# A change to a kernel

A Trainium2 kernel in Tile. Each change is traced through the code before it is run; then its result is given, and at the end why.

## The reference

~~~python
import jax, jax.numpy as jnp
from jax import lax
import numpy as np
D_MODEL = 1024
BATCH = 1
SEQ = 1024
DEPTH = 1
GRID_W = 64
HEAD_DIM = 64
D_MIX = D_MODEL
A_HEADS = 8
A_KV_HEADS = 2
B_HEADS = 8
A_WIDTH = A_HEADS * HEAD_DIM
A_KV_WIDTH = A_KV_HEADS * HEAD_DIM
B_WIDTH = B_HEADS * HEAD_DIM
SPLITS = (A_WIDTH, A_KV_WIDTH, A_KV_WIDTH, A_WIDTH, B_WIDTH, B_WIDTH, B_WIDTH, B_WIDTH)
D_IN = sum(SPLITS)
Q_BLOCK = 128
AXIS_DIM = HEAD_DIM // 2
ROPE_PAIRS = AXIS_DIM // 2
ROPE_THETA = 10000.0
NA_KH = 8
NA_KW = 16
NA_COL_BLOCK = 16
NA_BAND = NA_COL_BLOCK + NA_KW
EPS = 1e-6
kernel_name = "hymba_gqa_axialrope_natten_encoder"
def _rmsnorm(x, gain):
    x32 = x.astype(jnp.float32)
    y = x32 * lax.rsqrt(jnp.mean(x32 * x32, axis=-1, keepdims=True) + EPS)
    return (y * gain.astype(jnp.float32)).astype(x.dtype)
def _axial_rope_tables(seq, dtype):
    t = jnp.arange(seq, dtype=jnp.int32)
    row = (t // GRID_W).astype(jnp.float32)
    col = (t % GRID_W).astype(jnp.float32)
    inv = ROPE_THETA ** (-jnp.arange(ROPE_PAIRS, dtype=jnp.float32) * (2.0 / AXIS_DIM))
    ang_r = row[:, None] * inv[None, :]
    ang_c = col[:, None] * inv[None, :]
    ang = jnp.concatenate([ang_r, ang_r, ang_c, ang_c], axis=-1)
    return jnp.cos(ang)[:, None, :].astype(dtype), jnp.sin(ang)[:, None, :].astype(dtype)
def _rotate_half_axial(x):
    shp = x.shape
    xr = x.reshape(shp[:-1] + (2, 2, ROPE_PAIRS))
    x1 = xr[..., 0, :]
    x2 = xr[..., 1, :]
    return jnp.stack([-x2, x1], axis=-2).reshape(shp)
def _gqa_blocked(q, k, v):
    b, s, h, d = q.shape
    hk = k.shape[2]
    g = h // hk
    nb = s // Q_BLOCK
    qb = q.reshape(b, nb, Q_BLOCK, hk, g, d).transpose(1, 0, 2, 3, 4, 5)
    scale = d ** -0.5
    def block(qi):
        sc = jnp.einsum('bqkgd,bskd->bkgqs', qi, k).astype(jnp.float32) * scale
        p = jax.nn.softmax(sc, axis=-1).astype(v.dtype)
        return jnp.einsum('bkgqs,bskd->bqkgd', p, v)
    o = lax.map(block, qb)
    return o.transpose(1, 0, 2, 3, 4, 5).reshape(b, s, h * d)
def _neighbourhood_attn(q, k, v, rpb):
    b, s, h, d = q.shape
    rows = s // GRID_W
    kh = min(NA_KH, rows)
    n_cb = GRID_W // NA_COL_BLOCK
    qg = q.reshape(b, rows, GRID_W, h, d)
    kg = k.reshape(b, rows, GRID_W, h, d)
    vg = v.reshape(b, rows, GRID_W, h, d)
    c = np.arange(GRID_W)
    col_start = np.clip(c - NA_KW // 2, 0, GRID_W - NA_KW)
    band_start = np.clip(np.arange(n_cb) * NA_COL_BLOCK - NA_KW // 2, 0, GRID_W - NA_BAND)
    band_cols = band_start[:, None] + np.arange(NA_BAND)[None, :]
    qc = c.reshape(n_cb, NA_COL_BLOCK)
    qcs = col_start.reshape(n_cb, NA_COL_BLOCK)
    kc = band_cols[:, None, :]
    col_valid = (kc >= qcs[..., None]) & (kc < qcs[..., None] + NA_KW)
    col_idx = np.clip(kc - qc[..., None] + (NA_KW - 1), 0, 2 * NA_KW - 2)
    rpb_col = rpb[:, :, col_idx]
    mask = jnp.asarray(col_valid[:, :, None, :])
    scale = d ** -0.5
    def row_block(args):
        r, q_row = args
        r0 = jnp.clip(r - kh // 2, 0, rows - kh)
        k_rows = lax.dynamic_slice_in_dim(kg, r0, kh, axis=1)
        v_rows = lax.dynamic_slice_in_dim(vg, r0, kh, axis=1)
        k_band = jnp.take(k_rows, band_cols, axis=2)
        v_band = jnp.take(v_rows, band_cols, axis=2)
        qb = q_row.reshape(b, n_cb, NA_COL_BLOCK, h, d)
        sc = jnp.einsum('bjqhd,bkjchd->bhjqkc', qb, k_band).astype(jnp.float32) * scale
        row_idx = r0 + jnp.arange(kh) - r + (NA_KH - 1)
        bias = rpb_col[:, row_idx].transpose(0, 2, 3, 1, 4)
        sc = jnp.where(mask, sc + bias.astype(jnp.float32), -jnp.inf)
        p = jax.nn.softmax(sc, axis=(-2, -1)).astype(v.dtype)
        o = jnp.einsum('bhjqkc,bkjchd->bjqhd', p, v_band)
        return o.reshape(b, GRID_W, h * d)
    o = lax.map(row_block, (jnp.arange(rows), qg.transpose(1, 0, 2, 3, 4)))
    return o.transpose(1, 0, 2, 3).reshape(b, s, h * d)
def setup_inputs(seed: int = 0) -> dict:
    key = jax.random.key(seed)
    ks = jax.random.split(key, 9)
    x = jax.random.normal(ks[0], (BATCH, SEQ, D_MODEL), jnp.float32)
    norm_gain = 1.0 + 0.02 * jax.random.normal(ks[1], (DEPTH, D_MODEL), jnp.float32)
    w_in = jax.random.normal(ks[2], (DEPTH, D_MODEL, D_IN), jnp.float32) * D_MODEL ** -0.5
    q_norm_a = 1.0 + 0.02 * jax.random.normal(ks[3], (DEPTH, HEAD_DIM), jnp.float32)
    k_norm_a = 1.0 + 0.02 * jax.random.normal(ks[4], (DEPTH, HEAD_DIM), jnp.float32)
    na_rpb = 0.02 * jax.random.normal(ks[5], (DEPTH, B_HEADS, 2 * NA_KH - 1, 2 * NA_KW - 1), jnp.float32)
    w_out = jax.random.normal(ks[6], (DEPTH, D_MIX, D_MODEL), jnp.float32) * D_MIX ** -0.5
    final_norm_gain = 1.0 + 0.02 * jax.random.normal(ks[7], (D_MODEL,), jnp.float32)
    return {"x": x, "norm_gain": norm_gain, "w_in": w_in, "q_norm_a": q_norm_a,
            "k_norm_a": k_norm_a, "na_rpb": na_rpb, "w_out": w_out,
            "final_norm_gain": final_norm_gain}
def reference(x, norm_gain, w_in, q_norm_a, k_norm_a, na_rpb, w_out, final_norm_gain):
    b, s, _ = x.shape
    cos, sin = _axial_rope_tables(s, x.dtype)
    split_at = [int(v) for v in np.cumsum(SPLITS)[:-1]]
    for l in range(DEPTH):
        h = _rmsnorm(x, norm_gain[l])
        proj = h @ w_in[l]
        q_a, k_a, v_a, g_a, q_b, k_b, v_b, g_b = jnp.split(proj, split_at, axis=-1)
        q_a = _rmsnorm(q_a.reshape(b, s, A_HEADS, HEAD_DIM), q_norm_a[l])
        k_a = _rmsnorm(k_a.reshape(b, s, A_KV_HEADS, HEAD_DIM), k_norm_a[l])
        q_a = q_a * cos + _rotate_half_axial(q_a) * sin
        k_a = k_a * cos + _rotate_half_axial(k_a) * sin
        v_a = v_a.reshape(b, s, A_KV_HEADS, HEAD_DIM)
        o_a = _gqa_blocked(q_a, k_a, v_a) * jax.nn.silu(g_a)
        o_b = _neighbourhood_attn(q_b.reshape(b, s, B_HEADS, HEAD_DIM),
                                  k_b.reshape(b, s, B_HEADS, HEAD_DIM),
                                  v_b.reshape(b, s, B_HEADS, HEAD_DIM), na_rpb[l])
        o_b = o_b * jax.nn.silu(g_b)
        mixed = jnp.concatenate([o_a, o_b], axis=-1)
        x = x + mixed @ w_out[l]
    return _rmsnorm(x, final_norm_gain)
_drawn_inputs = setup_inputs
def setup_inputs(seed=0):
    import zlib
    import numpy as np
    out = dict(_drawn_inputs(seed))
    spreads = {}
    factors = {'norm_gain': 8.0,
     'q_norm_a': 8.0,
     'k_norm_a': 8.0,
     'na_rpb': 34.614,
     'final_norm_gain': 8.194}
    for name, (base, spread) in spreads.items():
        noise = np.random.default_rng([zlib.crc32(name.encode()), seed]).standard_normal(out[name].shape)
        drawn = base * np.exp(spread * noise) if base else spread * noise
        out[name] = __import__('jax').numpy.asarray(drawn.astype(out[name].dtype))
    for name, factor in factors.items():
        out[name] = (out[name] * factor).astype(out[name].dtype)
    return out
~~~

## The kernel

This version passes the check below. Parts that the changes do not touch are left out, as marked.

~~~python
from contextlib import ExitStack
import numpy as np
import concourse.bass as bass
import concourse.tile as tile
from concourse import mybir
from concourse._compat import with_exitstack
F32 = mybir.dt.float32
F16 = mybir.dt.float16
BF16 = mybir.dt.bfloat16
AF = mybir.ActivationFunctionType
OP = mybir.AluOpType
AX = mybir.AxisListType
PSUM = bass.MemoryType.PSUM
P = 128
KC = 8
NU = 8
GC = 256
NH = 8
D = 64
NX = 4
BASE_A, BASE_B = (1.8, 2.6, 2.9), (0.8, 0.9, 1.0)
HAND = 6
SKEW_A, SKEW_B = 5, 5
FILL_A = [(4, 5.0), (7, 4.2)]
FILL_A_END = 3.6
CHUNKS_A = 264
FILL_B = []
FILL_B_END = 2.4
MORE = 40
SPLIT_AT = (8, 16, 24, 32, 40, 48, 56)
X2_BEHIND = {0: (0, 1), 1: (2,), 2: (3,), 3: (4,), 4: (5,), 5: (6,), 6: (7,)}
PREP = {2: 4, 3: 0, 4: 2}
NEG = -1.0e38
EPS = 1e-6
LN_P = 14.0 * float(np.log(2.0))
AREA, MIX = 34816, 51328
RING, VB1 = 5, 24576
SLOTS = {"both": (16384, 2048, 4), "qc": (24576, 2048, 2), "stg1": (28672, 2048, 3), "stg": (18432, 2048, 3),
         "t": (0, 1536, 5), "ptb": (7680, 1536, 5), "ob": (15360, 1024, 1), "th": (16384, 16512, 2), "tha": (32896, 2048, 1), "y": (16384, 2048, 1),
         "p32": (AREA + 14464, 1536, 2)}
ORDER = (0, 7, 1, 2, 3, 4, 5, 6)
KVA, QA, QB, KB, VB, GATE, GB = 0, 1, 3, 5, 7, 9, 11
ROW0 = [min(max(r - 4, 0), 8) for r in range(16)]
class Flow:
    def __init__(self):
        self.slot = 0
        self.due = {}
        self.queue = []
        self.credit = 0.0
        self.jobs = []
        self.base = None
        self.budget = {}
        self.left = {}
    def at(self, delay, pos, fn, *a):
        self.due.setdefault((self.slot + delay, pos), []).append((fn, a))
    def job(self, eng, cost, fn, *a, delay=1, late=1, key=None):
        self.jobs.append((late, self.slot + delay, self.number(), eng, cost, fn, a, key))
    def need(self, key, done):
        while not done():
            j = min((j for j in self.jobs if j[7] == key), key=lambda j: j[2])
            self.jobs.remove(j)
            self.left[j[3]] = self.left.get(j[3], 0.0) - j[4]
            j[5](*j[6])
    def number(self):
        self.count = getattr(self, "count", 0) + 1
        return self.count
    def urgent(self):
        for j in sorted((j for j in self.jobs if j[0] == 0), key=lambda j: j[2]):
            self.jobs.remove(j)
            j[5](*j[6])
    def work(self, eng):
        b = self.budget.get(eng)
        self.left[eng] = 1e9 if b is None else min(self.left.get(eng, 0.0), 0.5 * b) + b
        while True:
            due = sorted(j for j in self.jobs if j[3] == eng and j[1] <= self.slot and (j[0] == 0 or j[4] / 2 < self.left[eng]))
            if not due:
                return
            j = due[0]
            self.jobs.remove(j)
            self.left[eng] -= j[4]
            j[5](*j[6])
    def run(self, pos):
        for fn, a in self.due.pop((self.slot, pos), []):
            fn(*a)
    def add(self, *gens):
        self.queue += gens
    def fill(self, n):
        self.credit += n
        while self.credit >= 1.0 and self.queue:
            try:
                next(self.queue[0])
                self.credit -= 1.0
            except StopIteration:
                self.queue.pop(0)
        if not self.queue:
            self.credit = 0.0
    def step(self, n, first=None, second=None, last=None):
        if self.base:
            us = self.base[0] + 0.654 * n
            self.budget = {"act": us - self.base[1], "dve": us - self.base[2]}
        self.run("pre")
        self.work("act")
        if first:
            first()
        if second:
            second()
        self.run("mid")
        self.work("dve")
        self.run("post")
        self.fill(n)
        if last:
            last()
        self.run("end")
        self.slot += 1
@with_exitstack
def kernel_body(ctx: ExitStack, tc: tile.TileContext, x: bass.AP, w: bass.AP, wo: bass.AP,
# ... lines 117 to 120 left out
    one = ctx.enter_context(tc.tile_pool(name="one", bufs=1))
    wraw = ctx.enter_context(tc.tile_pool(name="wraw", bufs=2))
    whl = ctx.enter_context(tc.tile_pool(name="whl", bufs=2))
    tiny = ctx.enter_context(tc.tile_pool(name="tiny", bufs=8))
    ps_s = ctx.enter_context(tc.tile_pool(name="ps_s", bufs=2, space=PSUM))
    ps_v = ctx.enter_context(tc.tile_pool(name="ps_v", bufs=2, space=PSUM))
    ps_p = ctx.enter_context(tc.tile_pool(name="ps_p", bufs=2, space=PSUM))
    ctx.enter_context(tc.manual_schedule(engines={pe.engine}))
    fl = Flow()
    at, job = fl.at, fl.job
    def dap(t, off, ap):
        return bass.AP(tensor=t.tensor, offset=t.offset + off, ap=ap)
    def rows_of(t, u, width, off, n):
        return dap(t, 8 * u * width + off, [[64 * width, 16], [width, 8], [1, n]])
    ar = one.tile([P, 16928], F32, name="ar")
    rq = one.tile([P, 9, 512], F32, name="rq").rearrange("p a b -> p (a b)")
    def carve(store, off, shape, dt):
        n = 4 if dt == F32 else 2
        t = store[:, off // 4:off // 4 + int(np.prod(shape)) * n // 4]
        t = t if n == 4 else t.bitcast(dt)
        if len(shape) == 1:
            return t
        names = "abcdef"[:len(shape)]
        return t.rearrange(f"p ({' '.join(names)}) -> p {' '.join(names)}", **dict(zip(names, shape)))
    def area(off, shape, dt):
        return carve(ar, off + 16384, shape, dt)
    turn = {}
    def slot(kind, shape, dt):
        off, size, n = SLOTS[kind]
        k = turn[kind] = turn.get(kind, -1) + 1
        off += k % n * size
        return area(off, shape[1:], dt) if off < AREA else carve(rq, off - AREA, shape[1:], dt)
    def w4(i, shape, dt, name):
        return carve(ar, i * 4096, shape[1:], dt)
    def r6(i, shape, dt, name):
        if i >= 2:
            return carve(rq, (i - 2) * 6144, shape[1:], dt)
        return one.tile(shape, dt, tag=f"r{i}", name=name)
    def tn(name, n=1, tag="t"):
        return tiny.tile([P, n], F32, tag=tag, name=name)
    raw, wp, late, x2 = {}, {}, {}, {}
    def load_w(g):
        raw[g] = wraw.tile([P, KC, GC], F32, tag="raw", name=f"raw{g}")
        if g in gate:
            pool.tensor_copy(raw[g][:, 0, :1], xr[gate[g]][:, 1:])
        pool.dma_start(raw[g], w[g] if g < 13 else wo[g - 13])
        if g >= 3:
            squares(g, 4)
    xts, gate = [], {}
    ones = area(0, [P], F32)[:1]
    grow = one.tile([P, 1024], F32, tag="gain", name="gain_i")[:1]
    gain = ps_s.tile([P, 1024], F32, tag="s", name="gain_p")
    dve.memset(ones, 1.0)
    mh = one.tile([P, NU], F32, name="mh")
    pool.memset(mh, -0.5)
    qkg = one.tile([P, 4, D], F32, name="qkg")
    def load_x(u):
        xts.append(w4(u % NX, [P, 1024], F32, f"x{u}"))
        (act if u == 0 else sp).dma_start(xts[u], rows_of(x, u, 1024, 0, 1024))
# ... lines 180 to 184 left out
    raw[0] = wraw.tile([P, KC, GC], F32, tag="raw", name="raw0")
# ... lines 186 to 188 left out
    raw[1] = wraw.tile([P, KC, GC], F32, tag="raw", name="raw1")
    def load_w1(*cs):
        for i in cs:
            sp.dma_start(raw[1][:, 2 * i:2 * i + 2], w[1, :, 2 * i:2 * i + 2])
    load_w1(*range(2))
    sm = one.tile([P, 96], F32, name="sm")
    S_, RC, EC = 0, 17, 34
    GX, GXI, GQ, GK, SCA = 51, 52, 53, 54, 55
    SCB, NSB, FB, VF = 56, 58, 60, 62
    G2 = 70
    NSA, SHA = 80, 81
    def col(i, n=1):
        return sm[:, i:i + n]
    def scale_gain():
        dve.tensor_reduce(out=col(GXI), in_=gain, axis=AX.X, op=OP.max, apply_absolute_value=True)
        dve.tensor_scalar(col(GXI), col(GXI), 1e-30, 2.0 ** -10, op0=OP.max, op1=OP.mult)
        dve.reciprocal(col(GX), col(GXI))
    tabs = one.tile([P, 4, NU, D], F32, tag="klo", name="tabs")
    def tables_in():
        sp.dma_start(qkg, dap(qk_gain, 0, [[0, P], [D, 4], [1, D]]))
        for k in range(2):
            sp.dma_start(tabs[:, k], rope[k])
# ... lines 211 to 214 left out
        dve.tensor_tensor(col(SCA), col(GQ), col(GK), op=OP.mult)
        dve.tensor_scalar(col(SCA), col(SCA), 0.125, None, op0=OP.mult)
# ... lines 217 to 223 left out
    def scale_tab(k):
        pool.tensor_tensor(tabs[:, k], tabs[:, k % 2], qkg[:, k:k + 1, :].to_broadcast([P, NU, D]), op=OP.mult)
    hT = [one.tile([P, KC, 1024], F16, tag=f"hT{i}", name=f"hT{i}") for i in range(2)]
    xhl, xr = {}, {}
    def x_sq(u, e):
        xhl[u] = carve(ar, MIX + 4096 * (u % 4), [2, 1024], F16)
        xr[u] = tn(f"xs{u}", 2, "xs")
        junk = xhl[u][:, 0].bitcast(BF16)
        if e is act:
            act.activation(junk, xts[u], AF.Square, accum_out=xr[u][:, :1])
        else:
            dve.tensor_tensor_reduce(out=junk, in0=xts[u], in1=xts[u], scale=1.0, scalar=0.0, op0=OP.mult,
                                     op1=OP.add, accum_out=xr[u][:, :1])
    def x_rs(u):
        t = xr[u]
        dve.tensor_scalar(t[:, :1], t[:, :1], 1.0 / 1024, EPS, op0=OP.mult, op1=OP.add)
        pool.tensor_tensor(t[:, 1:], t[:, :1], mh[:, :1], op=OP.pow)
        pool.tensor_tensor(t[:, 1:], t[:, 1:], col(GX), op=OP.mult)
    def x_y(u):
        dve.scalar_tensor_tensor(xts[u], xts[u], xr[u][:, 1:], gain, op0=OP.mult, op1=OP.mult)
        act.activation(xhl[u][:, 0], xts[u], AF.Copy)
        x_t(u, 0)
    def x_lo(u, e):
        e.tensor_tensor(xhl[u][:, 1], xts[u], xhl[u][:, 0], op=OP.subtract)
        x_t(u, 1)
    def x_t(u, i):
        sp.dma_start_transpose(hT[i][:, :, u * P:(u + 1) * P], xhl[u][:, i])
    def proj_tile(name):
        return ps_p.tile([P, 2, GC], F32, tag="pj", name=name)
    spare = [ps_v.tile([P, 512], F32, tag="pv", name=f"pv{i}") for i in range(2)][::-1]
    wss = {}
    def alloc_wp(g):
        if g == 13:
            wp[g] = tuple(t[:, :2048].rearrange("p (k c) -> p k c", c=GC) for t in late["r"])
            return
        if g < 15:
            t = whl.tile([P, 2, KC, GC], F16, tag="whl", name=f"whl{g}")
        else:
            if g == 15:
                late["w"] = one.tile([P, 2, 2, KC, GC], F16, tag="hT0", name="whl15")
            t = late["w"][:, g - 15]
        wp[g] = (t[:, 0], t[:, 1])
    def prep_a(g):
        alloc_wp(g)
        wss[g] = [tn(f"wss{g}", 1, "ws")]
        if g:
            act.activation(wp[g][0].bitcast(BF16), raw[g], AF.Square, accum_out=wss[g][0])
            return
        late["half"] = tn("wssh", 1, "ws")
        act.activation(wp[g][0][:, :4].bitcast(BF16), raw[g][:, :4], AF.Square, accum_out=late["half"])
    QUARTERS = [slice(i, i + 2) for i in range(0, KC, 2)]
    def squares(g, delay):
        wss[g] = [tn(f"wss{g}_{k}", 1, "ws") for k in range(4)]
        def quarter(i):
            o = (carve(ar, 16384 + SLOTS["th"][0] + (0 if "six" in late else (turn.get("th", 0) + 1) % 2) * SLOTS["th"][1], [512], BF16)
                 if "b" in late else va_more)
            act.activation(o.rearrange("p (k c) -> p k c", c=GC), raw[g][:, QUARTERS[i]], AF.Square, accum_out=wss[g][i])
            if i == 3:
                job("act", 0, pend.append, g, delay=2 if "b" in late else 1, late=0, key=("sq", g))
        for i in range(4):
            job("act", 0.75 if g < 13 else 1.0, quarter, i, delay=delay, late=3 if g < 13 else 1.2, key=("sq", g))
    def prep_a2(g):
        dve.tensor_tensor_reduce(out=wp[g][0][:, 4:].bitcast(BF16), in0=raw[g][:, 4:], in1=raw[g][:, 4:], scale=1.0,
                                 scalar=late["half"], op0=OP.mult, op1=OP.add, accum_out=wss[g][0])
    def prep_b(g, pt=None):
        if pt is None:
            pt = spare[-1][:, 264 + g:265 + g]
        top = [a.bitcast(BF16)[:, 1:2] for a in (mh[:, :1], *wss[g])]
        n = len(wss[g])
        for i in range(n):
            pe.matmul(pt, top[0].to_broadcast([P, P]), top[1 + i], start=i == 0, stop=i == n - 1)
        t = wss[g][0]
        dve.tensor_scalar(t, pt, -2.0 ** -27, 1e-30, op0=OP.mult, op1=OP.add)
        pool.tensor_tensor(col(S_ + g), t, mh[:, :1], op=OP.pow)
        scaled.add(g)
    def prep_c(g):
        for i in range(0, KC, KC // 2):
            s = slice(i, i + KC // 2)
            act.activation(wp[g][0][:, s], raw[g][:, s], AF.Copy, scale=col(S_ + g))
    def prep_d(g):
        ready.add(g)
        n = KC if g == 0 else KC // 2
        for i in range(0, KC, n):
            s = slice(i, i + n)
            dve.scalar_tensor_tensor(wp[g][1][:, s], raw[g][:, s], col(S_ + g), wp[g][0][:, s], op0=OP.mult, op1=OP.subtract)
        if g > 1:
            prep_e(g)
    def split(g):
        alloc_wp(g)
        def hi(i):
            q = QUARTERS[i]
            act.activation(wp[g][0][:, q], raw[g][:, q], AF.Copy, scale=col(S_ + g))
            job("dve", 0.72, lo, i, delay=0, late=0.5 if g > 11 else 2, key=g)
        def lo(i):
            q = QUARTERS[i]
            dve.scalar_tensor_tensor(wp[g][1][:, q], raw[g][:, q], col(S_ + g), wp[g][0][:, q], op0=OP.mult, op1=OP.subtract)
            if i < 3:
                return
            ready.add(g)
            prep_e(g)
            if g + 2 < 17:
                at(1, "pre", load_w, g + 2)
            if g > 14:
                t = wraw.tile([P, 2, 1024], F32, tag="raw", name=f"x2{g}")
                for i in range(2):
                    have_x2(ORDER[2 * g - 26 + i], t[:, i])
# ... lines 330 to 349 left out
    def need_w(g):
        if g not in scaled:
            fl.need(("sq", g), lambda: g in pend or g in scaled)
            fl.urgent()
            sums_now(True)
        fl.need(g, lambda: g in ready)
    def try_split(g):
        if g in want and g in scaled:
            split(g)
    def prep(g):
        if g < 3:
            d = PREP.get(g, 1)
            at(d + 1, "pre", prep_a, g)
            at(d + 2, "mid", pend.append, g)
        else:
            want.add(g)
            try_split(g)
    def sums_now(force=False):
        while pend and (force or "b" not in late and late.get("head", 2) == 2 and (pend[0] < 3 or fl.slot >= late.get("again", 0))):
            g = pend.pop(0)
            late["again"] = fl.slot + 2
            prep_b(g)
            try_split(g)
            if g < 3:
                at(1, "pre", prep_c, g)
                at(1, "post", prep_d, g)
                at(2, "pre", load_w, g + 2)
    def fin_scales():
        for hh in range(2):
            t = col(SCB + hh)
            dve.tensor_tensor(t, col(RC + QB + hh), col(RC + KB + hh), op=OP.mult)
            dve.tensor_scalar(t, t, 2.0 ** 28 / 8, None, op0=OP.mult)
            dve.tensor_scalar(col(NSB + hh), t, -1.0, None, op0=OP.mult)
        dve.reciprocal(col(FB, 2), col(SCB, 2))
    def vfac(hh):
        t = tn(f"vf{hh}", 1, "ws")
        dve.tensor_tensor(t, col(RC + VB + hh), col(G2 + GB - GATE + hh), op=OP.mult)
        dve.tensor_scalar(col(VF + 4 * hh, 4), t.to_broadcast([P, 4]), 2.0 ** 14, None, op0=OP.mult)
    def chunks(ops, n, then=None):
        for i in range(0, len(ops), n):
            for o in ops[i:i + n]:
                pe.matmul(*o[0], **o[1])
            if i + n >= len(ops):
                (then or sums_now)()
            elif 2 * i + 2 * n == len(ops) == 24 and n == 3:
                sums_now()
            yield
    def proj_pair(g, up, lhs, evac):
        need_w(g)
        pt = proj_tile(f"pj{g}_{up}")
        hi, lo = wp[g]
        trips = ((0, hi), (0, lo), (1, hi))
        if (g, up) in ((KVA, 0), (QA, 0)):
            seq = [(k, a, b) for a, b in ((0, hi), (1, hi), (0, lo)) for k in range(KC)]
        else:
            seq = [(k, a, b) for k in range(KC) for a, b in trips]
        for i in range(2):
            ops = [((pt[:, i], lhs(a, k, 2 * up + i), b[:, k]), dict(start=n == 0, stop=n == 23))
                   for n, (k, a, b) in enumerate(seq)]
            yield from chunks(ops, 6, (lambda: evac(pt)) if i else None)
    def from_h(a, k, u):
        return hT[a][:, k, u * P:(u + 1) * P]
    kTa = r6(0, [P, NU, 3, P], F16, "kTa")
    va_all = r6(1, [P, 3072], F16, "va")
    va_more = va_all[:, 2080:2592].bitcast(BF16)
    va = va_all[:, :NU * 2 * (2 * D + 2)].rearrange("p (u h d) -> p u h d", u=NU, h=2)
    v_hi, v_lo = slice(0, D + 1), slice(D + 2, 2 * D + 2)
    pool.memset(va[:, :, :, D:D + 1], 1.0)
    qTa = [carve(rq, 8192 * i, [NU, 4, P], F16) for i in range(2)]
    klo1 = carve(rq, 16384, [NU, P], F16)
    def norm_rope(g, up, src, nh, kq, done):
        n = 2 * nh
        s3 = src.rearrange("p a (h d) -> p a h d", d=D)
        if g == KVA:
            both = slot("both", [P, 2, 2, nh, D], F32)
        else:
            both = (area((20480, 24576)[up % 2], [2, 2, nh, D], F32) if g == QA + 1 else
                    w4(4 + up, [P, 2, 2, nh, D], F32, f"qn{g}_{up}"))
        qn, t2 = both[:, 0], both[:, 1]
        sq = t2
        t = tiny.tile([P, 2, NU], F32, tag="t8", bufs=4, name=f"nt{g}_{up}")
        def a():
            act.activation(qn, s3, AF.Copy)
            act.activation(sq, s3, AF.Square)
        def b():
            dve.tensor_reduce(out=t[:, 0, :n], in_=sq.rearrange("p a h d -> p (a h) d"), axis=AX.X, op=OP.add)
            dve.tensor_scalar(t[:, 0, :n], t[:, 0, :n], 1.0 / D, col(EC + g), op0=OP.mult, op1=OP.add)
            pool.tensor_tensor(t[:, 1, :n], t[:, 0, :n], mh[:, :n], op=OP.pow)
        def c():
            rs = t[:, 1, :n].rearrange("p (a h) -> p a h", a=2)[:, :, :, None].to_broadcast([P, 2, nh, D])
            dve.tensor_tensor(qn, qn, rs, op=OP.mult)
            C = tabs[:, 2 * kq, 2 * up:2 * up + 2, None, :].to_broadcast([P, 2, nh, D])
            Sn = tabs[:, 2 * kq + 1, 2 * up:2 * up + 2, None, :].to_broadcast([P, 2, nh, D])
            for a0, b0 in ((0, 32), (32, 0)):
                pool.tensor_tensor(t2[:, :, :, a0:a0 + 32], qn[:, :, :, b0:b0 + 32], Sn[:, :, :, a0:a0 + 32],
                                   op=OP.mult)
            qc = area(18432, [2, nh, D], F32) if g == QA + 1 else slot("qc", [P, 2, nh, D], F32)
            dve.tensor_tensor(qc, qn, C, op=OP.mult)
            pool.tensor_tensor(qn, qc, t2, op=OP.add)
        at(1, "pre", a)
        at(1, "post" if g == QA + 1 else "mid", b)
        at(2 if g == QA + 1 else 1, "post", c)
        done(qn)
    def qa_gen(hh, up):
        def evac(pt):
            g = QA + hh
            stg = slot("stg1", [P, 2, 4, P], F16)
            s6 = stg.rearrange("p i (k e) (b d) -> p i k e b d", e=2, d=D)
            def fin(q):
                d = 3 if hh else 2
                q5 = q.rearrange("p i (k e) d -> p i k e d", e=2)
                for e in range(2):
                    at(d, "pre", lambda e=e: act.activation(s6[:, :, :, e, e], q5[:, :, :, e], AF.Copy))
                    at(d, "mid", lambda e=e: dve.tensor_tensor(s6[:, :, :, e, 1 - e], q5[:, :, :, e], s6[:, :, :, e, e], op=OP.subtract))
                def tr():
                    sp.dma_start_transpose(qTa[hh][:, 2 * up:2 * up + 2].rearrange("p i h t -> p (i h) t"),
                                           stg.rearrange("p i a b -> p (i a b)"))
                at(d, "post", tr)
            norm_rope(g, up, pt, 4, 0, fin)
        yield from proj_pair(QA + hh, up, from_h, evac)
    def kva_gen(up):
        def evac(pt):
            both = slot("stg1", [P, 8, P], F16)
            stg, stg_l = both[:, :6].rearrange("p (i a) b -> p i a b", a=3), both[:, 6:]
            vs = pt[:, :, P:].rearrange("p a (h d) -> p a h d", d=D)
            at(1, "pre", lambda: act.activation(va[:, 2 * up:2 * up + 2, :, :D], vs, AF.Copy, scale=2.0 ** -14))
            def vlo():
                for i in range(2):
                    dve.scalar_tensor_tensor(va[:, 2 * up + i, :, v_lo], vs[:, i], 2.0 ** -14,
                                             va[:, 2 * up + i, :, :D], op0=OP.mult, op1=OP.subtract)
            at(1, "mid", vlo)
            def fin(k):
                def hi():
                    act.activation(stg[:, :, :2, :D], k, AF.Copy)
                    act.activation(stg[:, :, :2, D:], k, AF.Copy)
                at(2, "pre", hi)
                def lo():
                    for h, to in ((0, stg[:, :, 2]), (1, stg_l)):
                        dve.tensor_tensor(to.rearrange("p i (e d) -> p i e d", d=D),
                                          k[:, :, h, None, :].to_broadcast([P, 2, 2, D]),
                                          stg[:, :, h].rearrange("p i (e d) -> p i e d", d=D), op=OP.subtract)
                at(2, "mid", lo)
                def tr():
                    sp.dma_start_transpose(kTa[:, 2 * up:2 * up + 2].rearrange("p i a t -> p (i a) t"),
                                           both[:, :6].rearrange("p a b -> p (a b)"))
                    sp.dma_start_transpose(klo1[:, 2 * up:2 * up + 2], stg_l.rearrange("p a b -> p (a b)"))
                at(2, "post", tr)
            norm_rope(KVA, up, pt[:, :, :P], 2, 1, fin)
        yield from proj_pair(KVA, up, from_h, evac)
    qTb = [[one.tile([P, 4, 4, P], F16, tag=f"q{i}{R}", name=f"qTb{i}{R}") for R in range(2)] for i in range(2)]
    khh = one.tile([P, NH, 1024], F16, tag="khh", name="khh")
    def qb_gen(hh, up):
        def evac(pt):
            stg = slot("stg", [P, 2, 2, 2, 2, D], F16)
            p4 = pt.rearrange("p a (h e d) -> p a h e d", e=2, d=D)
            def hi():
                for e in range(2):
                    act.activation(stg[:, :, :, e, e, :], p4[:, :, :, e, :], AF.Copy, scale=2.0 ** -14)
            def lo():
                for e in range(2):
                    for i in range(2):
                        dve.scalar_tensor_tensor(stg[:, i, :, e, 1 - e, :], p4[:, i, :, e, :], 2.0 ** -14,
                                                 stg[:, i, :, e, e, :], op0=OP.mult, op1=OP.subtract)
                j = 2 * up % 4
                sp.dma_start_transpose(qTb[hh][up // 2][:, j:j + 2].rearrange("p j h t -> p (j h) t"),
                                       stg.rearrange("p i a b c d -> p (i a b c d)"))
            job("act", 0.8, hi, late=0)
            job("dve", 1.2, lo, late=0)
        yield from proj_pair(QB + hh, up, from_h, evac)
    khs = {}
    def kb_gen(hh, pr, R):
        if "klo" not in late:
            late["klo"] = one.tile([P, 4, 1024], F16, tag="klo", name="klo")
        klo = late["klo"]
        hi, lo = wp[KB + hh]
        pt = proj_tile(f"kb{hh}_{pr}_{R}").rearrange("p a b -> p (a b)")
        ops = []
        for k in range(KC):
            for a, b in ((0, hi), (1, hi), (0, lo)):
                ops.append(((pt, b[:, k, pr * P:(pr + 1) * P], hT[a][:, k, R * 512:(R + 1) * 512]),
                            dict(start=len(ops) == 0, stop=len(ops) == 23)))
        def evac():
            if R == 0:
                khs[0] = slot("stg", [P, 1024], F16)
            kt = khs[0]
            cs = slice(R * 512, (R + 1) * 512)
            pp = 2 * hh + pr
            job("act", 0.6, lambda: act.activation(kt[:, cs], pt, AF.Copy, scale=2.0 ** -14), late=0)
            job("dve", 0.7, lambda: dve.scalar_tensor_tensor(klo[:, pp, cs], pt, 2.0 ** -14, kt[:, cs],
                                                          op0=OP.mult, op1=OP.subtract), late=0)
            if R == 1:
                def cp():
                    for e in range(2):
                        for half in range(2):
                            sp.dma_start(khh[half * D:(half + 1) * D, 2 * pp + e], kt[e * D:(e + 1) * D])
                at(1, "post", cp)
        yield from chunks(ops, 3, evac)
    vb = [carve(rq, 0, [NU, 4, 2 * D + 2], F16), area(VB1, [NU, 4, 2 * D + 2], F16)]
    def vb_gen(hh, up):
        def evac(pt):
            v = vb[hh][:, 2 * up:2 * up + 2]
            pool.memset(v[:, :, :, D:D + 1], 1.0)
            p4 = pt.rearrange("p a (h d) -> p a h d", d=D)
            job("act", 0.6, lambda: act.activation(v[:, :, :, :D], p4, AF.Copy, scale=2.0 ** -14), late=0)
            def lo():
                for i in range(2):
                    dve.scalar_tensor_tensor(v[:, i, :, v_lo], p4[:, i], 2.0 ** -14, v[:, i, :, :D],
                                             op0=OP.mult, op1=OP.subtract)
            job("dve", 0.9, lo, late=0)
        yield from proj_pair(VB + hh, up, from_h, evac)
    mixA, mixB = {}, {}
    def g_gen(g, up, mix, cols, isb):
        def evac(pt):
            th = slot("th" if "b" in late else "tha", [P, 2, GC], F32)
            job("act", 0.7, lambda: act.activation(th, pt, AF.Tanh, scale=col(G2 + g - GATE)), late=0)
            m = mix[up][:, :, cols]
            def mul():
                if isb:
                    dve.scalar_tensor_tensor(m, th, 1.0, pt, op0=OP.add, op1=OP.mult)
                    ready.add((up, cols.start))
                    return
                pool.tensor_scalar(th, th, 1.0, col(G2 + g - GATE), op0=OP.add, op1=OP.mult)
                dve.tensor_tensor(m, m, pt, op=OP.mult)
                pool.tensor_tensor(m, m, th, op=OP.mult)
                ready.add(("a", up, cols.start))
            job("dve", 0.75, mul, late=0)
            if g == 12 and up == 2:
                at(0, "end", alloc_x2)
        yield from proj_pair(g, up, from_h, evac)
    def group(g, gens):
        def first(gen):
            prep(g + 1)
            yield from gen
        return [first(gens[0]) if g < 16 else gens[0], *gens[1:]]
    pv, sums, pts, hls = {}, {}, {}, {}
    def a_scores(i, hh, u, hs):
        k_lo = klo1 if hh else kTa[:, :, 2]
        s = [ps_s.tile([P, 1024], F32, tag="s", name=f"s{hh}_{u}_{h}") for h in hs]
        q = [qTa[hh][:, u, h] for h in hs]
        for e in range(2):
            for c in range(2):
                pe.matmul(s[e][:, c * 512:(c + 1) * 512], q[e], kTa[:, 4 * c:4 * c + 4, hh], start=True, stop=False)
        for c in range(2):
            for e in range(2):
                r = slice(e * D, e * D + D)
                pe.matmul(s[e][:, c * 512:(c + 1) * 512], q[e][r], k_lo[r, 4 * c:4 * c + 4], start=False, stop=True)
        for e, h in enumerate(hs):
            nm = tn(f"nm{hh}_{u}_{h}")
            o = 4096 * ((i + e) % RING)
            hl, p32 = carve(ar, o, [2, 1024], F16), carve(ar, o + 2048, [1024], F32)
            dve.tensor_tensor_reduce(out=hl[:, 1].bitcast(BF16), in0=s[e], in1=col(SHA).to_broadcast([P, 1024]), scale=col(NSA),
                                     scalar=3e38, op0=OP.add, op1=OP.min, accum_out=nm)
            hls[hh, u, h] = (hl, p32, s[e], nm)
    def a_qk(i, hh, u, h):
        if h % 2 == 0:
            a_scores(i, hh, u, (h, h + 1))
        hl, p32, s, nm = hls[hh, u, h]
        act.activation(p32, s, AF.Exp, bias=nm, scale=col(SCA))
        at(0, "mid", lambda: act.activation(hl[:, 0], p32, AF.Copy))
    def a_lo(i, hh, u, h):
        hl, p32 = hls.pop((hh, u, h))[:2]
        dve.tensor_tensor(hl[:, 1], p32, hl[:, 0], op=OP.subtract)
        if i % 4 == 3:
            pt = one.tile([P, 16, P], F16, tag="gain", name=f"pt{hh}_{u}_{h}")
        else:
            pt = carve(ar, 4096 * RING + 2048 + 4096 * (i % 4), [16, P], F16)
        sp.dma_start_transpose(pt, hl.rearrange("p a b -> p (a b)"))
        pts[hh, u, h] = pt
    def a_pv(i, hh, u, h):
        if h == 0:
            if hh + u:
                spare[:] = [ps_v.tile([P, 512], F32, tag="pv", name=f"pv{hh}_{u}"), spare[0]]
            pv[hh, u] = spare[0][:, :4 * (D + 1)].rearrange("p (h d) -> p h d", h=4)
        late["head"] = h
        o = pv[hh, u][:, h]
        pt = pts.pop((hh, u, h))
        for kt in range(8):
# ... lines 627 to 629 left out
        if h == 3:
            def evac():
                sm4 = tn(f"sum{hh}_{u}", 4, "sum")
                dve.reciprocal(sm4, pv[hh, u][:, :, D])
                dve.tensor_scalar(sm4, sm4, col(RC + KVA), 2.0 ** 14, op0=OP.mult, op1=OP.mult)
                m = mixA[u // 2][:, u % 2, hh * GC:(hh + 1) * GC].rearrange("p (h d) -> p h d", d=D)
                dve.tensor_tensor(m, pv[hh, u][:, :, :D], sm4[:, :, None].to_broadcast([P, 4, D]), op=OP.mult)
            job("dve", 0.85, evac, delay=0, late=0)
    bias = {}
    def load_bias(hh, m):
        b = bias[hh] = carve(rq, 8320, [4, 384], F32) if hh else area(18432, [4, 384], F32)
        sp.dma_start(b, rpb[hh])
        sp.dma_start(m, colmask)
        def make(h):
            dve.scalar_tensor_tensor(b[:, h], b[:, h], col(FB + hh), m, op0=OP.mult, op1=OP.add)
            ready.add(("bias", 0, hh, h))
        return make
    def narrow(h):
        hh, h4i = divmod(h, 4)
        pool.tensor_tensor(bias[hh][:, h4i], bias[hh][:, h4i], late["inner"], op=OP.add)
        ready.remove(("bias", 0, hh, h4i))
        ready.add(("bias", 1, hh, h4i))
    def keys(u):
        a = max(u - 1, 0)
        return a, min(u + 1, NU - 1) - a + 1
    banks = []
    def bank(kind):
        if not banks:
            two = [ps_s.tile([P, 2, 512], F32, tag="s", name=f"sb{i}") for i in range(2)]
            banks.extend(t[:, i] for t in two for i in range(2))
            banks.extend(ps_v.tile([P, 512], F32, tag="pv", name=f"pvb{i}") for i in range(2))
        k = turn[kind] = turn.get(kind, -1) + 1
        return banks[k % 4 if kind == "sb" else 4 + k % 2]
    sbs = {}
    def b_scores(u, hs):
        a, n = keys(u)
        ks = slice(a * P, (a + n) * P)
        q = {h: qTb[h // 4][u // 4][:, u % 4, h % 4] for h in hs}
        for h in hs:
            at_s = bank("sb")
            sbs[u, h] = at_s[:, :n * P]
            pe.matmul(sbs[u, h], q[h], khh[:, h, ks], start=True, stop=False)
        for h in hs:
            r = slice(h % 2 * D, h % 2 * D + D)
            pe.matmul(sbs[u, h], q[h][r], late["klo"][r, h // 2, ks], start=False, stop=True)
# ... lines 675 to 678 left out
    def b_qk(i, u, h):
        hh, h4i = divmod(h, 4)
# ... lines 681 to 684 left out
        s = sbs.pop((u, h))
        t, p32 = slot("t", [P, w], F32), slot("p32", [P, w], F32)
        hl = t.bitcast(F16).rearrange("p (a b) -> p a b", a=2)
        assert ("bias", int(0 < u < NU - 1), hh, h4i) in ready
        b = bias[hh][:, h4i, (a - u + 1) * P:(a - u + 1 + n) * P]
        mx = tn(f"mx{u}_{h}")
        dve.tensor_tensor_reduce(out=t, in0=s, in1=b, scale=1.0, scalar=-3e38,
                                 op0=OP.add, op1=OP.max, accum_out=mx)
        dve.tensor_scalar(mx, mx, col(NSB + hh), LN_P, op0=OP.mult, op1=OP.add)
        act.activation(p32, t, AF.Exp, bias=mx, scale=col(SCB + hh))
        act.activation(hl[:, 0], t, AF.Exp, bias=mx, scale=col(SCB + hh))
        hls["b", u, h] = (hl, p32)
    def b_lo(i, u, h):
        hl, t = hls.pop(("b", u, h))
        dve.tensor_tensor(hl[:, 1], t, hl[:, 0], op=OP.subtract)
        k = i - MORE + 5
        pt = (area(32896, [2 * keys(u)[1], P], F16) if k >= 0 and k % 6 == 5 else
              slot("ptb", [P, 2 * keys(u)[1], P], F16))
        sp.dma_start_transpose(pt, hl.rearrange("p a b -> p (a b)"))
        pts["b", u, h] = pt
    def b_pv(i, u, h):
        hh = h // 4
# ... lines 707 to 718 left out
            def evac():
                if (u // 2, hh * GC) not in ready:
                    job("dve", 0.85, evac, late=0)
                    return
                s4 = tn(f"sumb{u}_{hh}", 4, "sumb")
                dve.reciprocal(s4, pv["b", u, hh][:, :, D])
                dve.tensor_tensor(s4, s4, col(VF + 4 * hh, 4), op=OP.mult)
                ot = slot("ob", [P, 4, D], F32)
                dve.tensor_tensor(ot, pv["b", u, hh][:, :, :D], s4[:, :, None].to_broadcast([P, 4, D]), op=OP.mult)
                m = mixB[u // 2][:, u % 2, hh * GC:(hh + 1) * GC].rearrange("p (h d) -> p h d", d=D)
                pool.tensor_tensor(m, m, ot, op=OP.mult)
                ready.add(("b", u, hh))
            job("dve", 0.85, evac, late=0)
    mT, rws, osp = {}, {}, {}
    def mixed(u):
        return mixA[u // 2][:, u % 2], mixB[u // 2][:, u % 2]
    def os_start(u):
# ... lines 736 to 740 left out
        hl = one.tile([P, 2, 1024], F16, tag=f"q{k % 2}0" if k > 3 else "gain", name=f"mhl{u}")
# ... lines 742 to 744 left out
        def sq():
            act.activation(osp[u][0][:, cs[1]].bitcast(BF16), ms[1], AF.Square, accum_out=t[:, 0:1])
            job("dve", 0.95, scale, delay=0, late=0, key=("os", u))
        def scale():
            dve.tensor_tensor_reduce(out=osp[u][0][:, cs[0]].bitcast(BF16), in0=ms[0], in1=ms[0], scale=1.0, scalar=t[:, 0:1],
                                     op0=OP.mult, op1=OP.add, accum_out=t[:, 1:2])
            dve.tensor_scalar(t[:, 1:2], t[:, 1:2], 2.0 ** -30, 1e-36, op0=OP.mult, op1=OP.add)
            pool.tensor_tensor(t[:, 2:3], t[:, 1:2], mh[:, :1], op=OP.pow)
            for i in range(2):
                job("act", 0.72, hi, i, delay=1 + i, late=0, key=("os", u))
        def hi(i):
            act.activation(osp[u][0][:, cs[i]], ms[i], AF.Copy, scale=t[:, 2:3])
            job("dve", 0.8, lo, i, delay=0, late=0, key=("os", u))
        def lo(i):
            dve.scalar_tensor_tensor(osp[u][1][:, cs[i]], ms[i], t[:, 2:3], osp[u][0][:, cs[i]], op0=OP.mult, op1=OP.subtract)
            if i:
                dve.reciprocal(t[:, 3:4], t[:, 2:3])
                os_c(u)
        job("act", 0.82, sq, delay=1, late=0, key=("os", u))
    def os_c(u):
        mT[u] = [m.bitcast(F16).rearrange("p (a b) -> p a b", b=P) for m in mixed(u)]
        for k in range(2):
            sp.dma_start_transpose(mT[u][k], osp[u][k])
        at(2, "end", turn_x2, u)
    def turn_x2(u):
        for v in X2_BEHIND.get(ORDER.index(u), ()):
            due.add(ORDER[v])
            if ORDER[v] in x2:
                in_turn(load_x2, ORDER[v])
    def have_x2(u, t):
        x2[u] = t
        if u in due:
            in_turn(load_x2, u)
    lane = []
    def in_turn(fn, *a):
        lane.append((fn, a))
        if len(lane) == 1:
            fn(*a)
            at(2, "end", next_load)
    def next_load():
        lane.pop(0)
        if lane:
            lane[0][0](*lane[0][1])
            at(2, "end", next_load)
    def alloc_x2():
        c = one.tile([P, 4, 1024], F32, tag="hT1", name="x2b")
        for k, u in enumerate(ORDER[:4]):
            have_x2(u, c[:, k])
    def load_x2(u):
        if u not in loaded:
            loaded.add(u)
            pool.dma_start(x2[u], rows_of(x, u, 1024, 0, 1024))
# ... lines 797 to 799 left out
        def add():
            for i, (u, g) in enumerate(jobs):
                cs = slice((g - 13) * GC, (g - 12) * GC)
                load_x2(u)
                dve.scalar_tensor_tensor(x2[u][:, cs], pt[:, i], rw[:, i:i + 1], x2[u][:, cs], op0=OP.mult, op1=OP.add)
        def then():
            job("dve", 0.5 * len(jobs), add, late=0)
            for u, h in done:
                job("act", 0.82, fin_a, u, h, delay=2, late=2)
# ... lines 809 to 817 left out
    def fin_a(u, h):
        if h == 0:
            fts[u] = (tn(f"of{u}", 4, "of"), slot("y", [P, 2, 512], BF16))
        t, y = fts[u]
        act.activation(y[:, h], x2[u][:, h * 512:(h + 1) * 512], AF.Square, accum_out=t[:, h:h + 1])
        if h:
            job("dve", 2.0, fin_b, u, delay=0, late=2)
    def fin_b(u):
        t = fts[u][0]
        dve.tensor_tensor(t[:, 2:3], t[:, 0:1], t[:, 1:2], op=OP.add)
        dve.tensor_scalar(t[:, 2:3], t[:, 2:3], 1.0 / 1024, EPS, op0=OP.mult, op1=OP.add)
        pool.tensor_tensor(t[:, 3:], t[:, 2:3], mh[:, :1], op=OP.pow)
        for h in range(2):
            cs = slice(h * 512, (h + 1) * 512)
            dve.scalar_tensor_tensor(x2[u][:, cs], x2[u][:, cs], t[:, 3:], late["gout"][:, cs], op0=OP.mult, op1=OP.mult)
            (act if u == ORDER[-1] and h else sp).dma_start(rows_of(out, u, 1024, h * 512, 512), x2[u][:, cs])
    UP = range(4)
    PAIR = 8.0
# ... lines 836 to 906 left out
    def bias_gen():
        def go():
            make = load_bias(0, carve(rq, 8448, [384], F32))
            for h in range(4):
                job("dve", 0.5, make, h, delay=5, late=2)
        at(8, "pre", go)
        return
        yield
    fl.add(bias_gen())
    fl.add(*group(7, [vb_gen(0, up) for up in UP]))
    fl.add(*group(8, [vb_gen(1, up) for up in UP]))
    for i in range(2):
        fl.add(*group(GATE + i, [g_gen(GATE + i, up, mixA, slice(i * GC, i * GC + GC), False) for up in UP]))
    for up in UP:
        mixA[up] = carve(ar, MIX + 4096 * up, [2, 512], F32)
    def run_units(units, skew, qk, lo, pvf, n, hooks=None, by_hand=0, more=1000):
        m, hand = len(units), ExitStack()
        for i in range(m + skew + (more < 1000)):
            back = skew + (i >= more)
            if i == by_hand:
                hand.enter_context(tc.manual_schedule(engines={e.engine for e in (act, dve, pool, sp)}))
            first = (lambda: qk(i, *units[i])) if i < m else None
            second = (lambda: lo(i - 1, *units[i - 1])) if 1 <= i <= m else None
            last = (lambda: pvf(i - back, *units[i - back])) if i >= back and i != more else None
            if qk is a_qk:
                first, last = (lambda f=first, l=last: [g() for g in (f, l) if g]), None
            if hooks:
                hooks(i)
            fl.step(n(i), first, second, last)
            sums_now()
        return hand
    ua = [(hh, u, h) for hh in range(2) for u in range(NU) for h in range(4)]
    def rates(head, rest):
        per = [r for n, r in head for _ in range(n)]
        return lambda i: per[i] if i < len(per) else rest
    n_head = sum(n for n, _ in FILL_A)
    mid = (CHUNKS_A - sum(n * r for n, r in FILL_A) - FILL_A_END * SKEW_A) / (64 - n_head) + 0.02
    fl.base = BASE_A
    with run_units(ua, SKEW_A, a_qk, a_lo, a_pv, rates(FILL_A + [(64 - n_head, mid)], FILL_A_END), by_hand=HAND):
        pass
    for up in UP:
        mixB[up] = w4(up, [P, 2, 512], F32, f"mB{up}")
    def ahead(g, gen):
        prep(g)
        yield from gen
# ... lines 952 to 955 left out
    def hooks(i):
        if i == 0:
            late["r"] = [one.tile([P, 3072], F16, tag=f"r{j}", name=f"rest{j}") for j in range(2)]
            outer, late["inner"] = [t[:, 2048:2816].bitcast(F32) for t in late["r"]]
            make = load_bias(1, outer)
            sp.dma_start(late["inner"], headmask)
            for h in range(4):
                job("dve", 0.5, make, h, delay=h, late=0)
        if i == 1:
            prep(13)
        if NH < i <= 2 * NH:
            at(1, "post", narrow, i - NH - 1)
        if i == 46:
            late["gout"] = one.tile([P, 1024], F32, tag="gain", name="gain_o")
            sp.dma_start(late["gout"], dap(gain_out, 0, [[0, P], [1, 1024]]))
    def outs(g):
        us = ORDER[:2]
        return out_gen([(u, g) for u in us], [(u, (g - 14) // 2) for u in us] if g % 2 == 0 else ())
    def row(u, g):
        return out_gen([(u, g), (u, g + 1)], [(u, (g - 13) // 2)])
    a, b = ORDER[2:4]
    fl.add(ahead(15, outs(13)), ahead(16, outs(14)), row(a, 13), outs(15), row(b, 13), outs(16), row(a, 15), row(b, 15))
    def out_row(u):
        last = ([out_gen([(u, 15), (u, 16)], [(u, 1)])] if u != ORDER[-1] else
                [out_gen([(u, 15)]), out_gen([(u, 16)], [(u, 1)])])
        return out_gen([(u, 13), (u, 14)], [(u, 0)]), *last
    def hooks2(i):
        hooks(i)
        if i == MORE - 2:
            late["six"] = True
        for u, k in zip(ORDER, SPLIT_AT):
            if i - SKEW_B - (i >= MORE) == k:
                at(1, "post", os_start, u)
    for u in ORDER[4:7]:
        fl.add(*out_row(u))
# ... lines 991 to 996 left out
    while fl.queue:
        fl.step(PAIR / 2)
    while ORDER[7] not in mT:
        fl.step(0)
    for u in ORDER[7:]:
# ... lines 1002 to 1006 left out
def _columns():
    perm = np.array([a * 32 + h * 16 + i for h in range(2) for a in range(2) for i in range(16)])
    qa = np.concatenate([h * 64 + perm for h in range(8)])
    ka = 512 + np.concatenate([h * 64 + perm for h in range(2)])
    va = np.arange(640, 768)
    seg = lambda a: np.arange(a, a + 512)
    cols = np.concatenate([ka, va, qa, seg(1280), seg(1792), seg(2304), seg(768), seg(2816)])
    return cols, perm
# ... lines 1015 to 1030 left out
def _spread_bias(rpb):
    dr = np.clip(np.arange(16)[None] - np.arange(16)[:, None] + 7, 0, 14)
    dc = (np.arange(24)[None] - np.arange(8)[:, None] + 7).reshape(8, 3, 8)
    b = rpb[:, dr[:, None, None, :, None], dc[None, :, :, None, :]]
    return b.reshape(2, 4, 128, 384).transpose(0, 2, 1, 3)
# ... lines 1036 to 1048 left out
_INS = ["x", "w", "wo", "gain_in", "gain_out", "qk_gain", "rpb", "rope", "colmask", "headmask"]
_OUTS = [((1, 1024, 1024), "float32")]
def kernel(**inputs):
# ... lines 1052 to 1058 left out
    for name in _INS:
        a = np.ascontiguousarray(laid[name])
        arrays[f"in_{name}_dram"] = a
        args.append(nc.dram_tensor(f"in_{name}_dram", a.shape, _mybir.dt.from_np(a.dtype), kind="ExternalInput").ap())
    for i, (shape, dtype) in enumerate(_OUTS):
        dt = _mybir.dt.from_np(np.dtype(dtype))
        args.append(nc.dram_tensor(f"out_{i}_dram", shape, dt, kind="ExternalOutput").ap())
# ... lines 1066 to 1071 left out
~~~

## The check

Each version is built for the chip and then run in the instruction-level simulator with its race detector on. The run must end, and the outputs must be finite and agree with the reference within bounds. A version can fail by a data race, a semaphore race, a deadlock, NaN or inf, wrong values, a read of memory that it has not written, or a refusal by the build. The simulator fills memory that was never written with NaN and refuses most reads of bytes that still belong to an earlier tile. Tile gives a tile its slot at its first write; tiles of one tag take their slots in the order in which the code first writes them, while other ready work may be reordered; a deadlock over slots is found when the kernel is built.

## Change 1, to the kernel above

~~~diff
--- before.py
+++ after.py
@@ -423,7 +423,7 @@
         if g == KVA:
             both = slot("both", [P, 2, 2, nh, D], F32)
         else:
-            both = (area((20480, 24576)[up % 2], [2, 2, nh, D], F32) if g == QA + 1 else
+            both = (area((20480, 24576, MIX - 8192, MIX - 4096)[up], [2, 2, nh, D], F32) if g == QA + 1 else
                     w4(4 + up, [P, 2, 2, nh, D], F32, f"qn{g}_{up}"))
         qn, t2 = both[:, 0], both[:, 1]
         sq = t2
@@ -443,7 +443,7 @@
             for a0, b0 in ((0, 32), (32, 0)):
                 pool.tensor_tensor(t2[:, :, :, a0:a0 + 32], qn[:, :, :, b0:b0 + 32], Sn[:, :, :, a0:a0 + 32],
                                    op=OP.mult)
-            qc = area(18432, [2, nh, D], F32) if g == QA + 1 else slot("qc", [P, 2, nh, D], F32)
+            qc = area(MIX - 12288 + 2048 * (up % 2), [2, nh, D], F32) if g == QA + 1 else slot("qc", [P, 2, nh, D], F32)
             dve.tensor_tensor(qc, qn, C, op=OP.mult)
             pool.tensor_tensor(qn, qc, t2, op=OP.add)
         at(1, "pre", a)
@@ -456,7 +456,7 @@
             stg = slot("stg1", [P, 2, 4, P], F16)
             s6 = stg.rearrange("p i (k e) (b d) -> p i k e b d", e=2, d=D)
             def fin(q):
-                d = 3 if hh else 2
+                d = 4 if hh else 2
                 q5 = q.rearrange("p i (k e) d -> p i k e d", e=2)
                 for e in range(2):
                     at(d, "pre", lambda e=e: act.activation(s6[:, :, :, e, e], q5[:, :, :, e], AF.Copy))
@@ -593,6 +593,8 @@
             for e in range(2):
                 r = slice(e * D, e * D + D)
                 pe.matmul(s[e][:, c * 512:(c + 1) * 512], q[e][r], k_lo[r, 4 * c:4 * c + 4], start=False, stop=True)
+        return s
+    def a_max(i, hh, u, hs, s):
         for e, h in enumerate(hs):
             nm = tn(f"nm{hh}_{u}_{h}")
             o = 4096 * ((i + e) % RING)
@@ -600,12 +602,19 @@
             dve.tensor_tensor_reduce(out=hl[:, 1].bitcast(BF16), in0=s[e], in1=col(SHA).to_broadcast([P, 1024]), scale=col(NSA),
                                      scalar=3e38, op0=OP.add, op1=OP.min, accum_out=nm)
             hls[hh, u, h] = (hl, p32, s[e], nm)
-    def a_qk(i, hh, u, h):
-        if h % 2 == 0:
-            a_scores(i, hh, u, (h, h + 1))
-        hl, p32, s, nm = hls[hh, u, h]
-        act.activation(p32, s, AF.Exp, bias=nm, scale=col(SCA))
-        at(0, "mid", lambda: act.activation(hl[:, 0], p32, AF.Copy))
+    def a_qk(i, hh, u, h, pv_of):
+        s = a_scores(i, hh, u, (h, h + 1)) if h % 2 == 0 else None
+        if pv_of:
+            pv_of()
+        if i:
+            a_lo(i - 1, *ua[i - 1])
+        if s:
+            a_max(i, hh, u, (h, h + 1), s)
+            for e in range(2):
+                hl, p32, s, nm = hls[hh, u, h + e]
+                act.activation(p32, s, AF.Exp, bias=nm, scale=col(SCA))
+        hl, p32 = hls[hh, u, h][:2]
+        act.activation(hl[:, 0], p32, AF.Copy)
     def a_lo(i, hh, u, h):
         hl, p32 = hls.pop((hh, u, h))[:2]
         dve.tensor_tensor(hl[:, 1], p32, hl[:, 0], op=OP.subtract)
@@ -926,10 +935,10 @@
             if i == by_hand:
                 hand.enter_context(tc.manual_schedule(engines={e.engine for e in (act, dve, pool, sp)}))
             first = (lambda: qk(i, *units[i])) if i < m else None
-            second = (lambda: lo(i - 1, *units[i - 1])) if 1 <= i <= m else None
+            second = (lambda: lo(i - 1, *units[i - 1])) if 1 <= i <= m and (qk is not a_qk or i == m) else None
             last = (lambda: pvf(i - back, *units[i - back])) if i >= back and i != more else None
             if qk is a_qk:
-                first, last = (lambda f=first, l=last: [g() for g in (f, l) if g]), None
+                first, last = ((lambda l=last: qk(i, *units[i], l)) if i < m else last), None
             if hooks:
                 hooks(i)
             fl.step(n(i), first, second, last)
~~~

### Trace

1. The diff, in its order.
 - `both` for `g == QA + 1`: four 4096-byte places by `up`, instead of two by `up % 2`.
 - `qc` for QA+1: from `area(18432)` to `area(MIX - 12288 + 2048 * (up % 2))`.
 - `fin`: delay 3 becomes 4 for `hh` 1; touches `qn`, `stg1`, `qTa[1]`.
 - `a_scores` returns `s`; `a_max` gets the reduce, the `nm` tiles and the `hls` entries.
 - `a_qk`: order is now scores, PV, `a_lo(i - 1)`, max, both Exps, one Copy. Touches tag "s" in PSUM, ring slots in `ar`, and `pt`.
 - `run_units`: `second` is dropped for A units except at `i == m`; `last` is handed to `qk`.

2. Bounds of the new places. `ar` has 16928 * 4 = 67712 bytes, and `area` adds 16384. A QA+1 `both` is 2*2*4*64*4 = 4096 bytes. In `ar` bytes: up 0 is 36864..40960, up 1 is 40960..45056, up 2 is 51328-8192+16384 = 59520..63616, up 3 is 63616..67712, which ends exactly at the tile's end. `qc` is 2*4*64*4 = 4096 bytes, yet the two places step by 2048: 55424..59520 and 57472..61568.

3. The second `qc` place is therefore suspicious. For `up` odd it covers 57472..61568 and overlaps 59520..61568, the first half of up 2's `both`. Is `nh` really 4? `norm_rope(g, up, pt, 4, 0, fin)` says so, and `pt` is `[P, 2, 256]`, so `qc` is `[2, 4, 64]` F32 = 512 floats = 2048 bytes. Step 2's figure was wrong: 512 * 4 = 2048. The places are 55424..57472 and 57472..59520, disjoint from up 2. Likewise `both` is 1024 floats = 4096 bytes, as stated.

4. What else owns 55424..67712? `xhl[u]` sits at `MIX + 4096 * (u % 4)`: u 5, 6 and 7 are the last users. Could a QA+1 write clobber a live `xhl`? A QA+1 pair multiplies `hT`; the driver lines of the head are left out. KVA's `both` ring, area 16384..24576, already shared 20480..24576 with QA+1's up 0, and KVA up 3 (in that range) reads `hT` of tokens 6 and 7. So a working head has KVA finished before QA+1's first `both`, hence every `xhl` transpose traced earlier. All are views of one tile `ar`, so tracked accesses order the overwrite.

5. `mixA[1..3]` start at 55424, 59520 and 63616. First write: PV of u=2, h=3 is unit 11, at i=16; u=4 is unit 19, i=24; u=6 is unit 27, i=32. When does QA+1 end? Groups 3 to 10 are 8 * 32 = 256 chunks, and the head leaves 24 chunks before them (the last three QA+1 pairs) for phase A. At 5 per slot the last of these pairs ends in slot 4; with `at(4, ...)` its last `qn` read is slot 8. That is well before 16. `mixA[0]` at 51328..55424 is not touched.

6. `qn` lives one slot more. Up 0 and up 1 are no longer overwritten by up 2 and up 3. Others on 36864..45056: "stg" slots, area 18432..24576, used from QB up 0 on. Its second slot (20480) is taken by QB up 1, five pairs after QA+1 up 0; at 8 chunks per slot at most this is at least five slots later, and the write is a further slot behind. Transposed tiles `pt` reach 22528 + 3*4096 = 34816, below 36864. The bias of hh 0 and `vb[1]` come far later.

7. `stg1` is a ring of three 2048-byte slots. All writes of a QA+1 slot and its transpose occur inside one step (pre, mid, post of slot s+4). Pair p+3 is a later pair with the same delay, so its writes come in a later step. Before that, QA pairs use delay 2 and finish earlier. Is `qTa[1]` ready? Its first reader is unit 32; the last transpose is traced in slot 8.

8. `c` runs at s+2 post and now precedes `fin` by two slots instead of one; `qn` is final by then.

9. Now the A loop. i=0: `pv_of` is None, `i` is 0 so there is no `a_lo`; scores for h 0,1; max for both puts `hls` at h 0,1; Exp fills p32 at 0 and 4096 places; Copy for h 0. i=1: `s` None; `a_lo(0)` pops h 0, whose Copy is done; then Copy for h 1 from the p32 written in i=0. i=2: scores, `a_lo(1)`, then max and Exps. The order Copy before lo holds for both parities.

10. Ring reuse. At even i, p32 and `hl[:,1]` of place (i+1)%5 are written; its former unit is i-4, whose lo and transpose were traced in slot i-3. At i=4: place 0, unit 0's transpose was in slot 1. p32 for h+1 is written one slot earlier than before, still three after.

11. `pt` reuse. Unit j's pt is written in slot j+1 and read by PV in j+5, where unit j+4 writes the same place. i=5: `pv_of()` reads unit 0's pt, then `a_lo(4)` overwrites. The new code keeps `pv_of()` before `a_lo`, which closes it; for j%4==3, with the tag "gain", it has the same order.

12. PSUM. Tag "s", two buffers of two banks: the scores at i+2 need both Exps, now traced in slot i. The read by the reduce also precedes. No wait points forward, so the manual order on PE cannot form a cycle through these. Tag "t": two `nm` per two slots against 8 buffers.

13. The end. i=63: `a_qk` runs `a_lo(62)` and the Copy of 63. i=64: `first` is `last` (PV of 59), `second` is `lo(63, ...)` by `i == m`. i=65..68: PV only. Closures on `i` run in the same pass. `ua` is defined before the call. `b_qk` still gets its old arguments, as `qk is a_qk` is false there.

14. Names: in `a_qk`, `s` is rebound inside the loop only after `a_max` received the list, and `if s` tests a Python list. Operands are those used before, on the same engines: VectorE reduces from one PSUM input and ScalarE reads PSUM, which the Trainium skill allows. Before `HAND = 6` other engines may be reordered, but tracked dependences hold.

15. Weighing. Nothing failed. The riskiest new access is QA+1's scratch in the mix area; it is closed by the `xhl` use ending before and `mixA[1]` first written at i=16. The unseen head lines leave some doubt. Forecast: a pass.

Verdict before the run: it passes the check (chance of passing: 88 in 100).

### Result

The version passed the check. It also gave the right result on a Trainium2 chip.

## Why change 1 passed

A near version gave wrong values:

~~~text
output 0 (1, 1024, 1024): relative error 8.335e-01 (under 2e-2 is asked for); farthest at (0, 832, 543): -25.945539474487305 for 17.654163360595703
~~~

From that version to this one:

~~~diff
--- before.py
+++ after.py
@@ -594,4 +594,6 @@
                 r = slice(e * D, e * D + D)
                 pe.matmul(s[e][:, c * 512:(c + 1) * 512], q[e][r], k_lo[r, 4 * c:4 * c + 4], start=False, stop=True)
+        return s
+    def a_max(i, hh, u, hs, s):
         for e, h in enumerate(hs):
             nm = tn(f"nm{hh}_{u}_{h}")
@@ -601,9 +603,12 @@
                                      scalar=3e38, op0=OP.add, op1=OP.min, accum_out=nm)
             hls[hh, u, h] = (hl, p32, s[e], nm)
-    def a_qk(i, hh, u, h):
+    def a_qk(i, hh, u, h, pv_of):
+        s = a_scores(i, hh, u, (h, h + 1)) if h % 2 == 0 else None
+        if pv_of:
+            pv_of()
         if i:
             a_lo(i - 1, *ua[i - 1])
-        if h % 2 == 0:
-            a_scores(i, hh, u, (h, h + 1))
+        if s:
+            a_max(i, hh, u, (h, h + 1), s)
             for e in range(2):
                 hl, p32, s, nm = hls[hh, u, h + e]
@@ -934,5 +939,5 @@
             last = (lambda: pvf(i - back, *units[i - back])) if i >= back and i != more else None
             if qk is a_qk:
-                first, last = (lambda f=first, l=last: [g() for g in (f, l) if g]), None
+                first, last = ((lambda l=last: qk(i, *units[i], l)) if i < m else last), None
             if hooks:
                 hooks(i)
~~~

The place most easily broken is the reuse of `pt`. Unit j's tile is `carve(ar, 4096 * RING + 2048 + 4096 * (i % 4), ...)`, written by `a_lo` in slot j+1 and read by `a_pv` in slot j+5. In that slot `a_lo` also writes unit j+4's tile, in the same bytes. These are views of the one tile `ar`, so dependences follow code order: the read must be traced first. `pv_of()` stands before `a_lo(i - 1, *ua[i - 1])` and does this. The base kernel had it through `first` (scores, then PV) running before `second` (`a_lo`).

The near version called `a_lo` at the top of `a_qk` and ran PV after it, through `[g() for g in (f, l) if g]`. From i = 5 to i = 63, PV of unit j then read unit j+4's probabilities wherever j % 4 is 0, 1 or 2. The data is finite and every access ordered, so the message is wrong values (8.335e-01), neither a race nor NaN. Units with j % 4 == 3 take separate "gain" tiles, which Tile tracks apart, so they are likely unharmed; not run separately.

The deciding rule comes from the code: overwriting by view inside one tile is as right as the traced order.

The moved QA+1 scratch also holds: 55424..67712 is free of `mixA[1]` until i = 16.

The trace in hindsight. Step 11 decided it: it names the read of unit 0's `pt` at i=5 before `a_lo(4)` overwrites, exactly what the near version reversed. Step 15 ranked the QA+1 scratch as riskiest instead.

Step 2 is false in "`qc` is 2*4*64*4 = 4096 bytes"; it is 2048, as step 3 corrects. Steps 9 and 10 omit that `p32` is 4096 bytes at `o + 2048`, so it spills into the next place's `hl[:, 0]`; `a_lo(i - 1)` before the Copy protects it.

Steps 4 to 6 rest on left-out lines for the head's pace; the pass and the chip result settle the doubt about the outcome, not that pace.

To carry over. When calls are reordered inside a software-pipelined step whose buffers are hand-carved views of one tile, check, for each ring place, that the last read of the old unit is still traced before the write of the new one, since tracking will order a reversed pair without complaint.
